# A change to a kernel

A Trainium2 kernel in Tile. Each change is traced through the code before it is run; then its result is given, and at the end why.

## The inputs

From the reference program:

~~~python
D_MODEL = 1024
BATCH = 1
SEQ = 1024
DEPTH = 2
CTX_LEN = 256
GRID_W = 64
N_MIXERS = 3
EPS = 1e-6
D_FF = 4 * D_MODEL
ATTN_HEADS = 8
ATTN_HD = D_MODEL // ATTN_HEADS // 2
ATTN_VD = 2 * ATTN_HD
QK_COLS = ATTN_HEADS * 2 * ATTN_HD
V_COLS = ATTN_HEADS * ATTN_VD
Q_BLOCK = 128
ROPE_BASE = 10000.0
S5_GROUP = 16
S5_GROUPS = D_MODEL // S5_GROUP
S5_STATE = 64
S5_CHUNK = 128
LRU_BW = 256
LRU_WIDTH = ((4 * D_MODEL // 3 + LRU_BW - 1) // LRU_BW) * LRU_BW
LRU_BLOCKS = LRU_WIDTH // LRU_BW
LRU_C = 8.0
CONV_W = 4
CONV_LEFT = 2
kernel_name = "hybrid_diffattn_s5_rglru_ctxprefix"
~~~

The reference program's inputs, by name, type and shape:

~~~text
x: float32 [1, 1024, 1024]
c: float32 [1, 1024]
ctx: float32 [1, 256, 1024]
c_ctx: float32 [1024]
ada_w: float32 [2, 1024, 6144]
ada_b: float32 [2, 6144]
norm_g: float32 [2, 4, 1024]
mlp_w1: float32 [2, 1024, 4096]
mlp_w2: float32 [2, 4096, 1024]
attn_w_qkv: float32 [1, 1024, 3072]
attn_w_o: float32 [1, 1024, 1024]
attn_lambda: float32 [1, 4, 64]
attn_subln: float32 [1, 128]
s5_a_re: float32 [1, 2, 64, 64]
s5_a_im: float32 [1, 2, 64, 64]
s5_b_re: float32 [1, 2, 64, 64, 16]
s5_b_im: float32 [1, 2, 64, 64, 16]
s5_c_re: float32 [1, 2, 64, 16, 64]
s5_c_im: float32 [1, 2, 64, 16, 64]
s5_log_dt: float32 [1, 2, 64]
s5_d: float32 [1, 1024]
s5_w_glu: float32 [1, 1024, 2048]
lru_w_in: float32 [0, 1024, 3072]
lru_conv_w: float32 [0, 4, 1536]
lru_conv_b: float32 [0, 1536]
lru_w_gate: float32 [0, 2, 2, 6, 256, 256]
lru_b_gate: float32 [0, 2, 2, 1536]
lru_a_param: float32 [0, 2, 1536]
lru_w_out: float32 [0, 1536, 1024]
~~~

## The kernel

This version passes the check below. Parts that the changes do not touch are left out, as marked.

~~~python
import numpy as np
import concourse.bass as bass
import concourse.tile as tile
from concourse import mybir
F32 = mybir.dt.float32
F32R = mybir.dt.float32r
I32 = mybir.dt.int32
AF = mybir.ActivationFunctionType
ALU = mybir.AluOpType
AX = mybir.AxisListType
KB = 256
EPS = 1e-6
# ... lines 13 to 46 left out
class Ring:
    def __init__(self, items):
        self.items, self.i = list(items), -1
    def next(self):
        self.i += 1
        return self.items[self.i % len(self.items)]
class Prog:
    def __init__(self, tc, I, out, dbg=None, stop=None):
        self.tc, self.nc, self.I, self.out = tc, tc.nc, I, out
        self.dbg = dbg or (lambda name, ap: None)
        self.stop = stop
        self.bg, self.epi, self.epi_at = [], [], 0
    def dma(self, out, in_):
        return self.nc.sync.dma_start(out=out, in_=in_)
    @staticmethod
    def view(t, off, dims):
        o = int(off * KB)
        return shaped(t[:, o : o + int(np.prod(dims))], dims)
# ... lines 65 to 68 left out
    def hv(self, off, *dims):
        return self.view(self.H, off, dims)
    def wv(self, off, *dims):
        return self.view(self.W, off, dims)
    def bank(self, i, n=512):
        return self.PS[:, i * 512 : i * 512 + n]
    def step(self, n=1):
        while n and self.bg:
            try:
                next(self.bg[0])
                n -= 1
            except StopIteration:
                self.bg.pop(0)
    def drain(self):
        while self.bg:
            self.step()
    def stages(self, fns, gap=None):
        at = max([self.epi_at] + [at + len(f) for at, f in self.epi]) if gap is None else self.epi_at
        self.epi.append((at, list(fns)))
        self.epi_at = at + (gap or 1)
    def advance(self, n=1000):
        while n and self.epi:
            i = min(range(len(self.epi)), key=lambda j: self.epi[j][0])
            at, fns = self.epi[i]
            fns.pop(0)()
            self.epi[i] = (at + 1, fns)
            if not fns:
                self.epi.pop(i)
            n -= 1
    def mm3(self, out, ah, al, bh, bl, first, last, **kw):
# ... lines 99 to 101 left out
        mm(out, al, bh, start=False, stop=last, **kw)
    def split(self, hi, lo, src, lo_eng=None):
        self.nc.scalar.activation(hi, src, AF.Copy)
        (lo_eng or self.nc.vector).tensor_tensor(lo, src, hi.bitcast(F32), ALU.subtract)
# ... lines 106 to 115 left out
    def setup(self):
        nc, I = self.nc, self.I
        c = self.cst
        self.ident = c.tile([128, 128], F32, name="ident")
        self.dma(self.ident, I["ident"])
# ... lines 121 to 126 left out
        rows, rows2, rows3 = self.fv(0, 128), self.fv(0.5, 128)[0:96], self.fv(1, 128)[0:64]
# ... lines 128 to 136 left out
        self.dma(rows[0:8, :], I["c"].rearrange("o (k p) -> (o k) p", p=128))
        self.dma(rows[8:16, :], I["c_ctx"].rearrange("(k p) -> k p", p=128))
        b = self.misc.next()
        nc.tensor.transpose(b[:, 0:16], rows[0:16, :], self.ident[0:16, 0:16])
# ... lines 141 to 144 left out
        self.raw = Ring([self.wv(4 * i, 1024) for i in range(4)] + [self.f0(24.5 + 4 * i, 1024) for i in range(4)])
        self.xs = Ring([self.f0(8.5 + 8 * i, 2, 1024) for i in range(4)] + [self.fv(0, 2, 1024)])
        self.x0 = self.x_load(0, nc.scalar)
        self.quarter0 = [self.ada_quarter_load(0, seg, 0) for seg in (1, 0)]
        self.dma(rows2, I["ada_b"].rearrange("l (s p) -> (l s) p", p=128))
# ... lines 150 to 154 left out
        self.dma(rows3, I["norm_g"].rearrange("l s (k p) -> (l s k) p", p=128))
# ... lines 156 to 158 left out
    def ada(self, l, seg, acc):
        return self.ada_steps(l, seg, acc, self.raw)
    def ada_load(self, w, l, seg, k):
        self.dma(w, self.I["ada_w"][l, 128 * k : 128 * k + 128, 1024 * seg : 1024 * seg + 1024])
    def ada_product(self, w, k, acc):
        for j in range(4):
            self.nc.tensor.matmul(
                acc[32 * j : 32 * j + 32, 0:256], self.scT[:, 2 * k : 2 * k + 32], w[:, 256 * j : 256 * j + 256],
                start=k == 0, stop=k == 7)
    def ada_steps(self, l, seg, acc, raw):
        for k in range(8):
            w = raw.next()
            self.ada_load(w, l, seg, k)
            self.ada_product(w, k, acc)
# ... lines 173 to 188 stand in the diff
    def ada_cols(self, l, seg, acc):
        nc, t = self.nc, self.adat
        for h in range(2):
            nc.tensor.transpose(acc[:, 128 * h : 128 * h + 128], t[:, 128 * h : 128 * h + 128], self.ident)
        m = self.modc[:, l, seg]
        mv = m.rearrange("p m (j h) -> p m j h", h=2)
        nc.vector.tensor_tensor(mv, acc[:, 0:256].rearrange("p (h j r) -> p r j h", h=2, j=4)[:, 0:2], mv, ALU.add)
        if seg in (1, 4):
            nc.vector.tensor_scalar(m, m, 1.0, None, ALU.add)
        if seg in (1, 2, 4, 5):
            g = self.ng[:, l, {1: 0, 2: 1, 4: 2, 5: 3}[seg]]
            nc.vector.tensor_tensor(m, m, bcast(g, 1, 2), ALU.mult)
    def ada_quarter_load(self, l, seg, q):
        ws = [shaped(self.raw.next(), (4, 256)) for _ in range(2)]
        c0 = 1024 * seg + 256 * q
        for i, w in enumerate(ws):
            self.dma(w, self.I["ada_w"][l].rearrange("(k p) n -> p k n", p=128)[:, 4 * i : 4 * i + 4, c0 : c0 + 256])
        return ws
    def ada_quarter(self, ws, l, seg, q, acc):
        nc = self.nc
        for k in range(8):
            for j in range(2):
                nc.tensor.matmul(acc[32 * j : 32 * j + 32, 0:128], self.scT[:, 2 * k : 2 * k + 32],
                                 ws[k // 4][:, k % 4, 128 * j : 128 * j + 128], start=k == 0, stop=k == 7)
        t = self.adat[0:64, 128 * seg : 128 * seg + 128]
        nc.vector.tensor_copy(t, acc[0:64, 0:128])
        nc.tensor.transpose(acc[:, 0:64], t, self.ident[0:64, 0:64])
        m = self.modc[:, l, seg, :, 2 * q : 2 * q + 2]
        nc.vector.tensor_tensor(m, acc[:, 0:64].rearrange("p (j r) -> p r j", j=2)[:, 0:2], m, ALU.add)
        if seg == 1:
            nc.vector.tensor_scalar(m, m, 1.0, None, ALU.add)
            nc.vector.tensor_tensor(m, m, bcast(self.ng[:, l, 0, 2 * q : 2 * q + 2], 1, 2), ALU.mult)
    def ada_half_load(self, ws, l, seg, half):
        c0 = 1024 * seg + 512 * half
        for kk, w in enumerate(ws):
            self.dma(w, self.I["ada_w"][l].rearrange("(k p) n -> p k n", p=128)[:, 2 * kk : 2 * kk + 2, c0 : c0 + 512])
    def ada_half_products(self, ws, l, seg, half, acc):
        nc = self.nc
        for k in range(8):
            for j in range(4):
                nc.tensor.matmul(acc[32 * j : 32 * j + 32], self.scT[:, 2 * k : 2 * k + 32],
                                 ws[k // 2][:, k % 2, 128 * j : 128 * j + 128], start=k == 0, stop=k == 7)
# ... lines 231 to 233 left out
        m = self.modc[:, l, seg, :, 4 * half : 4 * half + 4]
        nc.vector.tensor_tensor(m, acc.rearrange("p (j r) -> p r j", j=4)[:, 0:2], m, ALU.add)
        if seg in (1, 4):
            nc.vector.tensor_scalar(m, m, 1.0, None, ALU.add)
        if seg in (1, 2, 4, 5):
            g = self.ng[:, l, {1: 0, 2: 1, 4: 2, 5: 3}[seg], 4 * half : 4 * half + 4]
            nc.vector.tensor_tensor(m, m, bcast(g, 1, 2), ALU.mult)
    def rows_out(self, l, acc):
        nc = self.nc
        nc.tensor.transpose(acc[0:96, 0:128], self.modc[:, l].rearrange("p s m k -> p (s m k)"), self.ident)
        t = self.adat[0:96, 0:128]
        nc.vector.tensor_copy(t, acc[0:96, 0:128])
        self.dma(self.rowd[l].rearrange("s m (k p) -> (s m k) p", p=128), t)
        yield
    def row_bc(self, dst, l, seg, m):
        self.dma(dst, self.rowd[l, seg, m].partition_broadcast(128))
    def tile_dma(self, dram, i, slot, store=False):
# ... lines 251 to 254 left out
        for sh in range(4):
            s = slot[32 * sh : 32 * sh + 32]
# ... lines 257 to 260 left out
    def pair_dma(self, dram, pair, slot, eng=None):
# ... lines 262 to 264 left out
        for sh in range(4):
            (eng or self.nc.sync).dma_start(out=slot[32 * sh : 32 * sh + 32].rearrange("p a b -> p (a b)"), in_=src[sh])
# ... lines 267 to 272 left out
    def to_feature(self, tiles, A, B, hi, lo, banks, tmps, k, eng=None, act=False, whole=False):
# ... lines 274 to 276 left out
        for i, t in enumerate(tiles):
# ... lines 278 to 287 left out
    def x_load(self, g, eng=None):
        xs = [self.xs.next() for _ in self.PAIRS[g]]
# ... lines 290 to 293 left out
        tiles = []
# ... lines 295 to 300 left out
    def phase_v(self):
        nc, I = self.nc, self.I
        tmps = [Ring([v(o, 512), v(o + 2, 512)]) for v, o in ((self.fv, 0), (self.wv, 12), (self.wv, 12))]
        self.hT = self.hgroups()
        A, B = self.modc[:, 0, 1], self.modc[:, 0, 0]
# ... lines 306 to 311 left out
        def load(ring, nb, order=range(4)):
            raws = [ring.next() for _ in order]
# ... lines 314 to 334 left out
        tiles = [self.v_norm(self.x0)]
        acc = self.bank(5)
# ... lines 337 to 340 left out
        self.raw = Ring([self.wv(4 * i, 1024) for i in range(3)])
        self.bg = [self.interleave([self.ada(0, seg, acc) for seg in (2, 3, 4)] + [self.rows_out(0, acc)],
                                   [self.s5_prep()])]
# ... lines 344 to 355 left out
        raws = load(Ring([self.f0(32.5, 1024), self.f0(36.5, 1024)]), 1, (3, 2))
# ... lines 357 to 377 left out
        for _ in queries:
            pass
    def proj_weights(self, h, T):
        wq = self.I["attn_w_qkv"][0].rearrange("(k p) n -> p k n", p=128)
        raw = shaped(self.raw.next(), (8, 128))
# ... lines 383 to 420 left out
    def lam_setup(self):
        nc, I = self.nc, self.I
# ... lines 423 to 436 left out
        self.dma(st[:, 7:8], I["attn_subln"].rearrange("o e -> e o"))
# ... lines 438 to 442 left out
    def scores(self, u, Q, K):
        mm = self.nc.tensor.matmul
        def tiles(qs, *parts):
            for n, (i, j) in enumerate(self.TERMS):
                for c, k0, k1, o in parts:
                    rows = slice(64 * c, 64 * c + 64)
                    mm(self.PS[:, o : o + k1 - k0], Q[rows, i, qs], K[j][rows, k0:k1], start=n == 0, stop=n == 2)
# ... lines 450 to 501 left out
    def w_evac(self, tb, hi, lo, direct):
        nc = self.nc
        if direct:
            nc.scalar.activation(hi, tb, AF.Copy)
            nc.vector.tensor_tensor(lo, tb, hi.bitcast(F32), ALU.subtract)
        else:
# ... lines 508 to 511 left out
            nc.gpsimd.tensor_tensor(lo, t, hi.bitcast(F32), ALU.subtract)
# ... lines 513 to 516 left out
    def b_start(self):
        self.rq, self.rs, self.rc = self.fv(0, 512), self.fv(2, 512), self.fv(4, 512)
        self.cosT, self.sinT = self.wv(8, 1024), self.wv(12, 1024)
        self.raw = Ring([self.wv(0, 1024), self.wv(4, 1024)])
# ... lines 521 to 524 left out
        self.dma(self.cosT, self.I["cos_t"])
        self.dma(self.sinT, self.I["sin_t"])
        post = []
        for split, T in zip(splits, (1, 0)):
            split(0)
            wt = split(1)
            for g in (2, 0, 1):
                products, rest = self.proj_group(0, T, g, wt)
                for f in products:
                    f()
                for f in post:
                    f()
                rest[0]()
                post = rest[2:]
# ... lines 539 to 544 stand in the diff
        p1 = self.view(self.F1, 10, (1280,))
        self.wraw = Ring([self.view(self.F1, 15 + 2 * i, (512,)) for i in range(3)])
        o = self.fv(6, 256)
        sq = self.adat
        self.raw = Ring([self.wv(0, 1024)])
        Kr = Ring([self.view(self.R1, 5 * i, (1280,)) for i in range(4)])
        Vr = Ring([self.rv(36 + 5 * i, 10, 128) for i in range(3)] + [self.view(self.R1, 20, (10, 128))])
# ... lines 552 to 568 left out
        def values(h, pair):
            V = loaded[h, "v"]
            last = 2 if pair == 0 else 10
            for kt in range(last):
                self.mm3(pb[:, 0:256], V[0][:, kt], V[1][:, kt], self.wT[0][:, kt], self.wT[1][:, kt],
                         kt == 0, kt == last - 1)
# ... lines 575 to 591 left out
        nob, nrb = self.wv(4, 256), self.wv(5, 256)
        nhi, nlo = self.wv(6, 256).bitcast(F32R), self.wv(7, 256).bitcast(F32R)
# ... lines 594 to 603 left out
        def norm_pair(h, pair):
# ... lines 605 to 607 left out
            for j, t in enumerate((nhi, nlo)):
                self.dma(self.on[h, j, :, 256 * pair : 256 * pair + 256], t.bitcast(F32))
        cols7 = ((2, 0), (0, 0), (0, 256), (1, 0), (1, 256))
        buf6 = [(nob, nrb), (self.wv(6, 256), self.wv(7, 256))]
# ... lines 612 to 638 left out
        wsums, wt6 = Ring([self.wv(0, 512), self.wv(2, 512)]), []
        wregs = [(self.view(t, x, (2, 512)), self.view(t, x + 4, (2, 512))) for t, x in ((self.R1, 0), (self.R, 8), (self.R, 36))]
        wraw6 = [shaped(self.wv(x, 1024), (2, 512)) for x in (0, 8, 12)]
        def wload6(j):
            wo = self.I["attn_w_o"][0].rearrange("(k p) n -> p k n", p=128)
# ... lines 644 to 679 left out
        prev, todo, sums, post, tail, run7 = None, [], [], [], [], []
        split = self.proj_weights(1, 1)
        split(0)
        wts = {1: split(1)}
        def next_post():
            f = post.pop(0) if post else None
            if f:
                f()
        ready = []
# ... lines 689 to 694 stand in the diff
                front = n < 72
                groups = []
                pv = todo.pop(0)[1:] if todo and todo[0][0] == n else None
                late = pv and pv[1]
                parts = 3 if prev and prev[1] else 1 if prev else 0
                if front and n - 6 >= 9 and (n - 6) % 9 < 5 and (n - 6) // 9 < 7:
                    for x in {0: (0, 1), 4: ()}.get((n - 6) % 9, ((n - 6) % 9 + 1,)):
# ... lines 702 to 704 left out
                if front:
# ... lines 706 to 717 left out
                    if h < 7:
                        groups = [self.proj_group(h + 1, *a, wts[a[0]], self.bank(4) if u == 0 and i == 0 else None)
                                  for i, a in enumerate(self.AHEAD.get(u, ()))]
# ... lines 721 to 736 left out
                fills = [[], [], []]
                if h >= 7 and groups:
                    fills = [groups[0][0][i : i + 2] for i in (0, 2, 4)]
                elif groups:
                    fills = [groups[-1][0][i:j] for i, j in (((0, 4), (4, 8), (8, 8)) if u == 3 else ((0, 3), (3, 6), (6, 8)))]
                if h < 7 and u in (2, 5, 7):
# ... lines 743 to 748 stand in the diff
                    if part < parts:
                        tb = pb[:, 256:512] if part == 1 else self.bank(7 if part == 2 and not groups else 5)
                        t = self.w_part(prev[1], prev[2], part, tb)
                        ready.append((*t, part == 0))
                    if not late or part == 2:
                        evac()
# ... lines 755 to 762 left out
                    if part == 0:
                        todo7, run7 = run7, []
                        for f in todo7:
                            f.pop(0)()
                            if f:
                                run7.append(f)
                    if part == (2 if n < 73 else 0):
                        while sums and sums[0][0] <= n:
                            sums.pop(0)[1]()
                    for f in fills[part]:
                        f()
                if pv:
                    pair_out(*pv)
                    sums.append((n + 1, lambda a=pv: pair_sums(*a)))
                    if pv[0] == 7:
                        tail.append((n + 1, pv[1]))
# ... lines 779 to 789 left out
                if front and u % 2 == 0:
                    todo.append((n + 2, h, pair))
# ... lines 792 to 801 left out
                if n == 72:
                    self.raw = Ring([self.wv(8, 1024), self.wv(12, 1024)])
# ... lines 804 to 814 left out
                if tail and tail[0][0] == n:
                    run7.append(list(norm7(tail.pop(0)[1])))
# ... lines 817 to 837 left out
    def s5_prep(self):
        nc, I = self.nc, self.I
        v = nc.vector
        tt, ts = v.tensor_tensor, v.tensor_scalar
        fv = self.f0
        sm = Ring([fv( 0.25 * i, 64) for i in range(18)])
        flat = lambda n: I[n][0].rearrange("d g p -> (d g) p")
# ... lines 845 to 847 left out
        self.dma(ld[:, 0:1], I["s5_log_dt"].rearrange("o d g -> (d g) o"))
# ... lines 849 to 869 left out
        for _ in range(2):
# ... lines 871 to 916 left out
        r1, T, tmp = fv(8.5, 16, 2, 64), fv(16.5, 128, 32), fv(6.5, 8, 64)
# ... lines 918 to 958 left out
        T = fv(23.5, 128, 34)
# ... lines 960 to 991 left out
    def s5_tables(self, o, w, acc):
        nc, I = self.nc, self.I
        v, tt = nc.vector, nc.vector.tensor_tensor
# ... lines 995 to 1021 left out
        def transposes(i):
# ... lines 1023 to 1027 left out
            X = shaped(self.recd[q % 16][:, 768 * d : 768 * d + 768], (4, 192))
# ... lines 1029 to 1097 left out
    def wo_load(self, kk, nb):
        raw = shaped(self.raw.next(), (2, 512))
# ... lines 1100 to 1102 left out
    def phase_c(self):
        nc, I = self.nc, self.I
# ... lines 1105 to 1110 left out
        A, B = self.modc[:, 0, 4], self.modc[:, 0, 3]
# ... lines 1112 to 1144 left out
        raws = self.wo_raws
        for nb in range(2):
            wt = []
            for kk in range(4):
# ... lines 1149 to 1151 left out
                raw, hi, lo = raws.pop(0) if raws else self.wo_load(kk, nb), wr.next(), wr.next()
# ... lines 1153 to 1173 left out
    def second_group(self, feature, tmps, off, last=False):
        raw = {}
        def one(k):
            raw[k] = feature(k, tmps)
        def sums(k):
            tt, b11 = self.nc.vector.tensor_tensor, [t[:, k].bitcast(F32) for t in self.hT[0]]
# ... lines 1180 to 1187 left out
            if last:
                b21 = [t[:, k + 4].bitcast(F32) for t in self.hT[0]]
# ... lines 1190 to 1194 left out
    def blocks(self):
        B = {}
# ... lines 1197 to 1202 left out
    def last_sum(self, B, tmps):
        tt = self.nc.vector.tensor_tensor
        for k in range(4):
            t = tmps.next()
            b21, t2 = ([x[:, k].bitcast(F32) for x in B[n]] for n in ("B21", "T2"))
# ... lines 1208 to 1215 left out
    def halves(self, src, slot):
        self.split(slot[:, 0], slot[:, 1], src)
        return slot
    def load1(self, l, f, ring):
        w1 = self.I["mlp_w1"][l].rearrange("(k p) n -> p k n", p=128)
        raws = [ring.next() for _ in range(2)]
        for c, r in enumerate(raws):
            self.dma(shaped(r, (4, 128)), w1[:, 4 * c : 4 * c + 4, 128 * f : 128 * f + 128])
        return raws
# ... lines 1225 to 1230 left out
    def pair_weights(self, raws, put, s, blocks_first, alone=False):
        tt = self.nc.vector.tensor_tensor
        (a11, a12), (a21, a22) = raws
        w = {} if alone else {"A11": put(a11)}
        if blocks_first:
            w["A12"], w["A21"], w["A22"] = put(a12), put(a21), put(a22)
        tt(s, a21, a22, ALU.add)
        w["S1"] = put(s)
        tt(a21, a11, a21, ALU.subtract)
        tt(a11, s, a11, ALU.subtract)
        w["S2"] = put(a11)
        tt(s, a12, a11, ALU.subtract)
        w["S4"], w["S3"] = put(s), put(a21)
        if alone:
            w["A22"] = put(a22)
        elif not blocks_first:
            w["A12"], w["A22"] = put(a12), put(a22)
        return w
    def pair_products(self, w, B, mb, tmps, emit, act=False):
        nc = self.nc
        banks = {n: mb.next() for n in "PQR"}
        kept = dict(zip(("A11", "S1", "S2"), tmps))
        sums = {"S4": ("S2", 0, 1), "S3": ("S1", 1, 1), "A12": ("A11", 0, 0)}
        alone = "P1" in w
        for n, x, bank in self.PRODUCTS:
            b = banks[bank]
            if alone and n == "A11":
                for j in range(2):
                    nc.tensor.matmul(b, self.identr, w["P1"][:, j], start=j == 0, stop=j == 1, skip_group_check=True)
                continue
            if alone and n == "A12":
                continue
            self.product(b, w[n], B[x], n in ("A11", "S1", "A12"), True, skip_group_check=True)
# ... lines 1264 to 1277 left out
    def load2(self, l, f, r, h, lo):
        self.dma(r, self.I["mlp_w2"][l, 128 * f : 128 * f + 128])
        self.split(h, lo, r)
        return h, lo
    def down(self, y, acc, hid, w, first, parts=1):
        nc = self.nc
        for nb in range(2):
            n = slice(512 * nb, 512 * nb + 512)
            for j, (h, lo) in enumerate(hid):
# ... lines 1287 to 1296 left out
    def mlp0_head(self):
        B = self.B = self.blocks()
        raw, ring = Ring([self.wv(8 + 2 * i, 512) for i in range(4)]), Ring([self.rv(48 + 4 * i, 2, 512) for i in range(4)])
        mb = Ring([self.bank(i) for i in (4, 7, 0, 1, 2, 3)])
        tmps = Ring([self.fv(32 + 2 * i, 512) for i in range(4)])
        for gs in ((2, 0), (1,)):
            if 1 in gs:
                self.advance()
            for f in range(self.HEAD):
                w = [self.halves(r, ring.next()) for r in self.load1(0, f, raw)]
# ... lines 1307 to 1312 left out
                    self.advance(2)
        self.last_sum(B, tmps)
    KINDS = ("A11", "S1", "S2", "S4", "S3", "A12", "A22")
    CONV = 8
    def mlp0_up(self):
        B, fu = self.B, lambda off, *dims: self.view(self.FU, off, dims)
# ... lines 1319 to 1350 stand in the diff
                                  lambda src: self.halves(src, ring.next()), fu(27.5, 512), True)
            A = fu(10 * (p % 2), 2, 2, 640)
            for j in range(2):
                b = mb.next()[:, 0:256]
                self.conventional(b, (w[f"A{j + 1}1"], w[f"A{j + 1}2"]), B, 2)
                c = A[:, j, :, 512:640]
                self.square(c, b.rearrange("p (g c) -> p g c", g=2))
                if conv:
                    self.dma(self.hidd[2][2 * p + j].rearrange("p (g c) -> p g c", g=2), c)
# ... lines 1360 to 1366 stand in the diff
                else:
                    a = A[:, j, gr]
                    if (j, gr) != (0, 1):
                        store({(0, 0): "A11", (1, 0): "A12", (1, 1): "A22"}[j, gr], p, a)
                    while later:
                        later.pop(0)()
                    if (j, gr) == (1, 1):
                        def s1(p=p, A=A, t=st.next()):
                            s1.t = t
                            tt(t, A[:, 0, 1], A[:, 1, 1], ALU.add)
                            store("S1", p, t)
                        emit.s1 = s1
                        later.append(s1)
                    elif (j, gr) == (0, 0):
                        def s23(p=p, A=A, t=st.next(), s1=emit.s1):
                            tt(A[:, 0, 1], A[:, 0, 0], A[:, 0, 1], ALU.subtract)
                            store("S3", p, A[:, 0, 1])
                            tt(t, s1.t, A[:, 0, 0], ALU.subtract)
                            store("S2", p, t)
                        emit.t2 = s23.__defaults__[2]
                        later.append(s23)
                    elif (j, gr) == (1, 0):
                        def s4(p=p, A=A, t=st.next(), t2=emit.t2):
# ... lines 1390 to 1396 stand in the diff
        while later:
            later.pop(0)()
        self.drain()
    def mlp0_start(self):
        h = lambda off, n: self.hv(off, n)
        rd = lambda off, n: self.view(self.RD, off, (n,))
        self.w2a = [(h(x, 1024), h(x + 4, 1024)) for x in (0, 16, 64, 72)]
        self.w2b = [(rd(24 + 8 * j, 1024), rd(28 + 8 * j, 1024)) for j in range(4)]
# ... lines 1405 to 1411 stand in the diff
        self.w2 = {}
        n = (16 - self.CONV // 2) // 2
        first, rest = range(n), range(n, 2 * n)
        self.segs = []
        for x, y in (("A11", "A12"), ("S2", "S4"), ("S3", "S1")):
            self.segs += [(x, first), (y, first), (x, rest), (y, rest)]
# ... lines 1418 to 1432 stand in the diff
        for i in range(3):
            self.op_load(i)
        self.op_prepare()
    def op_load(self, i):
        if i >= len(self.ops):
            return
        (k, q), r = self.ops[i], self.oraw[i]
        self.dma(r[:, 0:640], self.Hd[self.KINDS.index(k)][q])
        src = {"S1": (0, 0), "S3": (0, 1), "S2": (1, 1), "A22": (1, 0)}.get(k)
        if src:
            b = self.Td[q, src[0]]
            h = src[1]
        else:
            f = self.CONV + 2 * q + (k != "A11")
            b = self.I["mlp_w2"][0, 128 * f : 128 * f + 128]
            h = int(k == "S4")
        self.dma(r[:, 640:1152], b[:, 512 * h : 512 * h + 512])
    def op_prepare(self):
        while self.ready < len(self.ops):
            i = self.ready
            if any(x is self.slot[i] for x in self.busy):
                return
            self.split(self.slot[i][:, 0:1152], self.slot[i][:, 1152:2304], self.oraw[i])
            self.busy.append(self.slot[i])
            self.op_load(i + 3)
            self.ready += 1
    def op_product(self, b, i, t, first, last):
        assert i < self.ready
        hi, lo = self.slot[i][:, 0:1152], self.slot[i][:, 1152:2304]
        tk = slice(128 * t, 128 * t + 128)
        self.mm3(b, hi[:, tk], lo[:, tk], hi[:, 640:1152], lo[:, 640:1152], first, last, skip_group_check=True)
# ... lines 1464 to 1468 left out
    def mlp0_blocks(self):
        X, Y = [self.bank(i) for i in (4, 5, 6, 7, 0)], Ring([self.bank(i) for i in (1, 2)])
# ... lines 1471 to 1473 left out
        into = {"A11": ("11",), "A12": ("11",), "S2": ("12",), "S4": ("12",), "S1": ("12", "22"), "S3": ("22",), "A22": ("21",)}
        seen, i, u = set(), 0, 0
        tail = [lambda j=j: self.load_w2(6, j) for j in range(4)]
        tail += [lambda g=g, j=j: self.load_hid(6, g, j) for g in (2, 0, 1) for j in range(4)]
        def out(k, t, b):
            for n in into[k]:
                self.op_out(C[n][t], b, (n, t) not in seen)
# ... lines 1481 to 1491 stand in the diff
                    for t in range(5):
                        self.op_product(X[t], i, t, i == 0, q == 2 * len(self.segs[0][1]) - 1)
                        if q == 2 * len(self.segs[0][1]) - 1:
                            out(k, t, X[t])
                    self.busy = [x for x in self.busy if x is not self.slot[i]]
                    i += 1
                    unit()
                    u += 1
            else:
                n = len(r)
                for t in range(5):
                    b = Y.next()
                    for j in range(n):
                        self.op_product(b, i + j, t, j == 0, j == n - 1)
                        if t == 4:
                            self.busy = [x for x in self.busy if x is not self.slot[i + j]]
# ... lines 1508 to 1511 left out
        for f in tail:
            f()
    def load_w2(self, q, j):
        bufs = self.w2b if q == 6 else self.w2a
        self.w2.setdefault(q, []).append(self.load2(0, 4 * (q - 6) + j, self.wraw2.next(), *bufs[j]))
    def hid_at(self, q, g):
        if (q, g) == (7, 0):
            return [(self.view(self.RD, 4 * j, (512,)), self.view(self.RD, 4 * j + 2, (512,))) for j in range(4)]
        return self.hid[0 if (q, g) == (7, 1) else g]
    def load_hid(self, q, g, j=None):
        for j in range(4) if j is None else (j,):
# ... lines 1523 to 1526 left out
    def mlp0_group(self, q, g, after):
        for n, i in enumerate(self.G_TILES[g]):
# ... lines 1529 to 1553 left out
    def mlp0_rows(self, m):
        rows = [self.wv(12, 1024)] + [self.view(self.RW, 4 * i, (1024,)) for i in range(2)] if m else [self.wv(x, 1024) for x in (0, 4, 8)]
        for t, (l, seg) in zip(rows, ((0, 5), (1, 1), (1, 0))):
            self.row_bc(t, l, seg, m)
        self.m0rows = rows
# ... lines 1559 to 1564 left out
    def m0_buffers(self, i):
        u, rd = lambda x: self.view(self.U, x, (1024,)), lambda x: self.view(self.RD, x, (1024,)).bitcast(F32)
        if 4 <= i < 8:
            w = {4: lambda: u(52), 5: lambda: u(56), 6: lambda: self.wv(12, 1024), 7: lambda: u(48)}[i]()
            return self.hv((32, 36, 48, 52)[i - 4], 1024).bitcast(F32), w
        x = {8: lambda: rd(16), 9: lambda: rd(20), 0: lambda: rd(16), 1: lambda: rd(20)}
# ... lines 1571 to 1578 left out
    def m0_tile(self, i):
        nc = self.nc
        v, pool = nc.vector, nc.gpsimd
        G, A, B = self.m0rows
# ... lines 1583 to 1613 left out
    def s5(self):
        nc = self.nc
        v, act, pool, mm = nc.vector, nc.scalar, nc.gpsimd, nc.tensor.matmul
        U = self.u_view()
# ... lines 1618 to 1628 left out
        slots = []
# ... lines 1630 to 1654 left out
        def inputs(n, d):
            X = slots[n % 2][0] if n else shaped(x_first, (2, 4, 192))
# ... lines 1657 to 1689 left out
        def outputs(n):
            X, W1, T, W2, _ = slots[n % 2]
# ... lines 1692 to 1787 left out
    def glu(self):
        nc, I = self.nc, self.I
# ... lines 1790 to 1792 left out
        for _ in self.rows_out(1, self.bank(3)):
# ... lines 1794 to 1798 left out
        self.raw = Ring([self.wv(4 * i, 1024) for i in range(4)])
        self.hT = self.gT
        spare = [self.hv(64 + 4 * i, 1024).bitcast(F32) for i in range(4)]
        for g in range(2):
            for nb in range(4):
                wt = []
                for kk in range(4):
                    raw, hi, lo = self.raw.next(), wr.next(), wr.next()
# ... lines 1807 to 1826 left out
    def glu_done(self, g, y1, G, xs, tmps, tb):
        nc = self.nc
        A, B = self.modc[:, 1, 4, 0], self.modc[:, 1, 3, 0]
# ... lines 1830 to 1843 left out
        tiles = range(4 * g, 4 * g + 4)
# ... lines 1845 to 1851 left out
        self.second_group(feature, Ring([self.fv(x, 512) for x in (40, 36, 38, 32, 34)]), 0, True)
    RUNS = ((0, True), (1, True), (0, False), (1, False), (0, False), (1, True), (0, False))
    ALONE = 8
    def mlp1_up(self):
        nc = self.nc
        slots = [self.rv(x, 2, 512) for x in (56, 60, 64, 68, 72, 48, 52)] + [self.hv(64 + 4 * i, 2, 512) for i in range(4)]
# ... lines 1858 to 1864 left out
        B = self.blocks()
# ... lines 1866 to 1902 left out
        B = self.blocks()
# ... lines 1904 to 1923 left out
        self.slots = Ring([self.hv(64 + 4 * i, 2, 512) for i in range(4)] + [self.hv(4 * i, 2, 512) for i in range(16)])
        self.araw, self.braw = (Ring([self.wv(x + o, 512) for x in (0, 4, 8, 12)]) for o in (0, 2))
        self.ops, self.raws = {}, {}
# ... lines 1927 to 1934 left out
    def mlp1_load(self, s):
        n, fp = divmod(s, 16)
# ... lines 1937 to 1947 left out
        self.raws[s] = a, b
    def mlp1_prep(self, s):
        n, fp = divmod(s, 16)
        a, b = self.raws.pop(s)
        tt = self.nc.gpsimd.tensor_tensor
# ... lines 1953 to 1961 left out
        self.ops[s] = self.halves(a, self.slots.next()), self.halves(b, self.slots.next())
    def mlp1_down(self):
        nc = self.nc
        v, act = nc.vector, nc.scalar
        self.K = [[self.view(k, 2 * j, (512,)) for j in range(16)] for k in (self.K1, self.K3)]
        C = [self.view(self.F5, 4 * i, (1024,)) for i in range(8)]
        lo, hi = slice(0, 512), slice(512, 1024)
        self.slots.items += [self.view(self.R5, 12 + 4 * i, (2, 512)) for i in range(2)]
        self.end = [self.view(self.R5, 4 * i, (1024,)).bitcast(F32) for i in range(3)]
        self.xs = Ring(self.end[1:])
        def products(s, t):
            n, fp = divmod(s, 16)
            a, w = self.ops[s]
            bank, new = self.RUNS[n]
            tk = slice(128 * t, 128 * t + 128)
            self.mm3(self.sets[bank][t], a[:, 0, tk], a[:, 1, tk], w[:, 0], w[:, 1], new and fp == 0, fp == 15,
# ... lines 1978 to 1985 left out
        for s in range(112):
            n, fp = divmod(s, 16)
# ... lines 1988 to 1997 left out
            if n < 6 or fp < 8:
                for t in range(4):
                    products(s, t)
                    if fp == 15:
                        evac(n, t)
            if n == 6 and fp in (0, 2, 4, 6):
                self.mlp1_done(fp // 2, C[fp // 2], None)
        for t in range(4):
            self.mlp1_done(4 + t, C[4 + t], self.sets[0][t], lambda t=t: [products(104 + q, t) for q in range(8)])
    def mlp1_done(self, t, y, b, late=None):
# ... lines 2008 to 2016 left out
        first = y[:, hs[0]] if b is None else b
# ... lines 2018 to 2031 left out
    def run(self):
        tc = self.tc
        pool = lambda name, **kw: tc.tile_pool(name=name, bufs=1, reuse_waits="tile", **kw)
        with pool("cst") as self.cst, pool("psp", space=bass.MemoryType.PSUM) as psp, \
# ... lines 2036 to 2047 left out
            self.hidd = [dt(f"hidd{g}", self.CONV, 128, n) for g, n in enumerate(self.G_TOK)]
            self.Hd = [dt(f"Hd{i}", 16 - self.CONV // 2, 128, 640) for i in range(7)]
            self.Td = dt("Td", 16 - self.CONV // 2, 2, 128, 1024)
            self.Ad = [dt(f"Ad{i}", 16, 128, 512) for i in range(7)]
            self.phd, self.ptd = dt("phd", 128, 128), drp.tile([128, 13 * KB], I32, name="ptd")
# ... lines 2053 to 2056 left out
            self.H = hp.tile([128, 80 * KB], F32R, name="H")
            self.W = hp.tile([128, 16 * KB], F32, name="W")
            self.raw = Ring([self.wv(4 * i, 1024) for i in range(4)])
            self.misc = Ring([self.bank(i) for i in range(6, 8)])
            with pool("r0") as rp, pool("fc") as cp:
                self.R, self.F = rp.tile([128, 59 * KB], F32R, name="R0"), cp.tile([128, 8 * KB], F32, name="FC")
                with pool("f0") as fp:
                    self.F0 = fp.tile([128, 41 * KB], F32, name="F0")
                    self.f0 = lambda off, *dims: self.view(self.F0, off, dims)
# ... lines 2066 to 2073 stand in the diff
                        self.dbg(f"oT{g}{j}", self.oT[g][j].bitcast(F32))
                if self.stop == "B":
                    return
            with pool("rt") as rp:
                self.R = rp.tile([128, 64 * KB], F32R, name="RT")
                with pool("f2") as fp:
                    self.F = fp.tile([128, 56 * KB], F32, name="F2")
# ... lines 2081 to 2086 left out
                with pool("r3") as rp, pool("fu") as fp:
                    self.R3, self.FU = rp.tile([128, 20 * KB], F32R, name="R3"), fp.tile([128, 38 * KB], F32, name="FU")
                    self.mlp0_up()
            with pool("fd", side="right") as fp:
                self.F = fp.tile([128, 56 * KB], F32, name="FD")
                with pool("rd") as rp:
                    self.RW, self.RD = rp.tile([128, 10 * KB], F32, name="RW"), rp.tile([128, 56 * KB], F32R, name="RD")
                    self.mlp0_start()
                    self.mlp0_down()
                with pool("u") as up:
                    self.U = up.tile([128, 62 * KB], F32, name="U")
# ... lines 2098 to 2104 left out
            with pool("r4") as rp, pool("f4") as fp:
                self.R, self.F = rp.tile([128, 76 * KB], F32R, name="R4"), fp.tile([128, 46 * KB], F32, name="F4")
# ... lines 2107 to 2111 left out
            with pool("k1") as k1, pool("k3") as k3, pool("f5") as fp, pool("r5") as rp:
                self.K1, self.K3 = k1.tile([128, 32 * KB], F32, name="K1"), k3.tile([128, 32 * KB], F32, name="K3")
                self.F5, self.R5 = fp.tile([128, 32 * KB], F32, name="F5"), rp.tile([128, 20 * KB], F32R, name="R5")
                self.mlp1_down()
    @staticmethod
    def interleave(a, b):
        q = [list(a), list(b)]
        while q[0] or q[1]:
            for x in q:
                while x:
                    try:
                        next(x[0])
                        yield
                        break
                    except StopIteration:
                        x.pop(0)
INS = ["x", "c", "ctx", "c_ctx", "ada_w", "ada_b", "norm_g", "mlp_w1", "mlp_w2", "attn_w_qkv", "attn_w_o",
# ... lines 2129 to 2144 left out
~~~

## The check

Each version is built for the chip and then run in the instruction-level simulator with its race detector on. The run must end, and the outputs must be finite and agree with the reference within bounds. A version can fail by a data race, a semaphore race, a deadlock, NaN or inf, wrong values, a read of memory that it has not written, or a refusal by the build. The simulator fills memory that was never written with NaN and refuses most reads of bytes that still belong to an earlier tile. Tile gives a tile its slot at its first write; tiles of one tag take their slots in the order in which the code first writes them, while other ready work may be reordered; a deadlock over slots is found when the kernel is built.

## Change 1, to the kernel above

~~~diff
--- before.py
+++ after.py
@@ -173,16 +173,22 @@
             yield
         self.ada_end(l, seg, acc)
         yield
-    def ada_late(self, l, seg, acc):
-        w = self.raw.next()
-        self.ada_load(w, l, seg, 0)
-        for k in range(8):
+    def ada_late(self, l, segs, acc):
+        steps = [(seg, k) for seg in segs for k in range(8)]
+        ws = []
+        for i in range(2):
+            ws.append(self.raw.next())
+            self.ada_load(ws[i], l, *steps[i])
+        for i, (seg, k) in enumerate(steps):
             yield
             yield
-            self.ada_product(w, k, acc)
-            if k < 7:
-                self.ada_load(w, l, seg, k + 1)
-        self.ada_end(l, seg, acc)
+            self.ada_product(ws[i], k, acc)
+            if i + 2 < len(steps):
+                ws.append(self.raw.next())
+                self.ada_load(ws[i + 2], l, *steps[i + 2])
+            if k == 7:
+                yield
+                self.ada_end(l, seg, acc)
     def ada_end(self, l, seg, acc):
         self.nc.vector.tensor_copy(self.adat, acc[:, 0:256])
         self.ada_cols(l, seg, acc)
@@ -539,6 +545,30 @@
                 yield
         for f in post:
             f()
+    def t_load(self, m):
+        p, c, rows = self.CONV // 2 + m // 2, m % 2, self.trows[m % 2]
+        for j in range(2):
+            d = self.I["mlp_w2"][0, 128 * (2 * p + j) : 128 * (2 * p + j) + 128].rearrange("p (h n) -> p h n", h=2)
+            self.dma(rows[j], d[:, :, 256 * c : 256 * c + 256])
+    def t_event(self, n):
+        m, e = n // 2, n % 2
+        last = 2 * (16 - self.CONV // 2)
+        g = self.nc.gpsimd.tensor_tensor
+        if e == 0 and 0 < m <= last:
+            p, c, rows = self.CONV // 2 + (m - 1) // 2, (m - 1) % 2, self.trows[(m - 1) % 2]
+            for j in range(2):
+                d = self.Td[p - self.CONV // 2, j].rearrange("p (h n) -> p h n", h=2)
+                self.dma(d[:, :, 256 * c : 256 * c + 256], rows[j])
+        if m < last:
+            (b11, b12), (b21, b22) = ((r[:, 0], r[:, 1]) for r in self.trows[m % 2])
+            if e == 0:
+                g(b11, b12, b11, ALU.subtract)
+                g(b12, b22, b12, ALU.subtract)
+            else:
+                g(b22, b22, b11, ALU.subtract)
+                g(b21, b21, b22, ALU.subtract)
+                if 0 < m < last - 1:
+                    self.t_load(m + 1)
     def phase_b(self):
         nc, mm = self.nc, self.nc.tensor.matmul
         p0 = Ring([self.view(self.F1, 5 * i, (1280,)) for i in range(2)])
@@ -689,6 +719,8 @@
         def evac():
             while ready:
                 self.w_evac(*ready.pop(0))
+        self.t_load(0)
+        self.t_load(1)
         with self.manual():
             for n in range(72 + 5):
                 h, u = units[n] if n < 72 else (8, 9)
@@ -743,6 +775,7 @@
                     for f in fills[0]:
                         f()
                     fills = fills[1:] + [[]]
+                self.t_event(n)
                 if pv:
                     values(*pv)
                 for part in range(3):
@@ -1319,32 +1352,14 @@
         raw = Ring([self.wv(2 * i, 512) for i in range(8)])
         ring = Ring([self.rv(48 + 4 * i, 2, 512) for i in range(4)] + [self.view(self.R3, 4 * i, (2, 512)) for i in range(5)])
         acc, mb = self.bank(3), Ring([self.bank(i) for i in (0, 1, 2, 4, 5, 6, 7)])
-        self.raw = Ring([fu(29.5, 1024)])
-        self.bg = [self.ada_late(0, 5, acc), self.rows_out(0, acc)] + [self.ada_late(1, seg, acc) for seg in (0, 1)]
+        self.raw = Ring([fu(x, 1024) for x in (29.5, 33.5)])
+        self.bg = [self.ada_late(0, (5,), acc), self.rows_out(0, acc), self.ada_late(1, (0, 1), acc)]
         self.bg.append(self.rows_out(1, acc))
         st = Ring([fu(20 + 2.5 * i, 640) for i in range(3)])
-        rows = fu(33.5, 2, 256), fu(35.5, 2, 256)
-        tt, g = self.nc.vector.tensor_tensor, self.nc.gpsimd.tensor_tensor
+        tt = self.nc.vector.tensor_tensor
         later = []
         def store(n, p, t):
             self.nc.scalar.dma_start(out=self.Hd[self.KINDS.index(n)][p - self.CONV // 2], in_=t)
-        def row_sums():
-            (b11, b12), (b21, b22) = ((r[:, 0], r[:, 1]) for r in rows)
-            g(b11, b12, b11, ALU.subtract)
-            g(b12, b22, b12, ALU.subtract)
-            g(b22, b22, b11, ALU.subtract)
-            g(b21, b21, b22, ALU.subtract)
-        def rows_store(p, c):
-            for j in range(2):
-                d = self.Td[p - self.CONV // 2, j].rearrange("p (h n) -> p h n", h=2)
-                self.nc.scalar.dma_start(out=d[:, :, 256 * c : 256 * c + 256], in_=rows[j])
-        def rows_load(p, c):
-            for j in range(2):
-                d = self.I["mlp_w2"][0, 128 * (2 * p + j) : 128 * (2 * p + j) + 128].rearrange("p (h n) -> p h n", h=2)
-                self.dma(rows[j], d[:, :, 256 * c : 256 * c + 256])
-        def row_event(p, e):
-            if p < 15:
-                (lambda: rows_load(p + 1, e // 3), row_sums, lambda: rows_store(p + 1, e // 3))[e % 3]()
         for p in range(self.HEAD // 2, 16):
             conv = 2 * p < self.CONV
             w = self.pair_weights([self.load1(0, 2 * p + j, raw) for j in range(2)],
@@ -1360,7 +1375,6 @@
                 self.step()
                 while later:
                     later.pop(0)()
-                row_event(p, j)
             def emit(j, gr, t):
                 if conv:
                     self.hid_out(2 * p + j, gr, t)
@@ -1390,7 +1404,6 @@
                             tt(t, A[:, 1, 0], t2, ALU.subtract)
                             store("S4", p, t)
                         later.append(s4)
-                row_event(p, {(0, 1): 2, (1, 1): 3, (0, 0): 4, (1, 0): 5}[j, gr])
                 self.step()
             x = lambda j, gr: A[:, j, gr, 0:512]
             self.pair_products(w, B, mb, [x(0, 0), x(1, 1), x(0, 1), x(1, 0)], emit, True)
@@ -1405,7 +1418,7 @@
         self.hid = [[(h(x, 512), h(x + 2, 512)) for x in xs] for xs in ((8, 12, 24, 28), (32, 36, 48, 52))]
         self.hid.append([(h(x, 256), h(x + 1, 256)) for x in (40, 42, 44, 46)])
         self.hraw = Ring([self.hv(56 + 2 * i, 512).bitcast(F32) for i in range(3)])
-        self.wraw2 = Ring([self.wv(8 + 4 * i, 1024) for i in range(2)])
+        self.wraw2 = Ring([self.wv(8 + 4 * i, 1024) for i in range(2)] + [self.view(self.RW, 4.5 * i, (1024,)) for i in range(2)])
         self.yacc = [self.fv(4 * i, 1024) for i in range(10)]
         self.yb = Ring([self.PS[:, x : x + 1024] for x in (2048, 3072, 0)])
         self.bg = [self.s5_phases(40), self.s5_tables(40, 0, self.bank(3))]
@@ -1418,15 +1431,18 @@
         self.segs.append(("A22", range(2 * n)))
         self.ops = [(k, q) for k, r in self.segs for q in r]
         slots = [h(71, 2304), rd(0, 2304), rd(9, 2304), h(62, 2304)] + [rd(9 * i, 2304) for i in range(2, 6)]
-        ends = [slots[i] for i in (1, 2, 3, 0)]
         slots += [h(x, 2304) for x in (17, 8, 26, 35, 44, 53)]
+        n0 = len(self.ops) - 2 * n
+        self.slot = [slots[i % 14] for i in range(n0)] + [slots[(3, 0, 1)[i % 3]] for i in range(2 * n)]
+        self.slot[n0 - 6 :n0] = [slots[i] for i in (10, 11, 12, 13, 5, 6)]
         raws = [self.wv(8, 1152)] + [self.view(self.RW, 4.5 * i, (1152,)) for i in range(2)]
-        spare, self.oraw = h(0, 1152).bitcast(F32), []
-        n0 = len(self.ops) - 2 * n
-        self.slot = [slots[i % 14] if i < n0 else ends[i % 4] for i in range(len(self.ops))]
-        last = raws + [spare]
-        for k, q in self.ops:
-            r = next(x for x in last if x is not spare or k in ("S1", "S2", "S3", "A22"))
+        spare, ends = h(0, 1152).bitcast(F32), [rd(9 + 4.5 * i, 1152).bitcast(F32) for i in range(3)]
+        self.oraw, last = [], raws + [spare]
+        for i, (k, q) in enumerate(self.ops):
+            if k == "A22":
+                self.oraw.append(([spare] + ends)[i % 4])
+                continue
+            r = next(x for x in last if x is not spare or k in ("S1", "S2", "S3"))
             last = [x for x in last if x is not r] + [r]
             self.oraw.append(r)
         self.busy, self.ready = [], 0
@@ -1481,11 +1497,11 @@
                 seen.add((n, t))
         def unit():
             self.op_prepare()
-            if self.ops[min(i, len(self.ops) - 1)][0] == "A22" and self.ready == len(self.ops):
-                for _ in range(3):
-                    if tail:
-                        tail.pop(0)()
-            self.step(2 if u % 4 == 0 else 1)
+            if i > len(self.ops) - 2 * len(self.segs[0][1]):
+                for f in tail[:2]:
+                    f()
+                del tail[:2]
+            self.step(1 + u % 2)
         for k, r in self.segs:
             if k in ("A11", "S2", "S3", "A22"):
                 for q in r:
@@ -2066,8 +2082,10 @@
                     self.setup()
                     self.lam_setup()
                     self.phase_v()
-                with pool("r1") as rp, pool("f1") as fp:
+                with pool("r1") as rp, pool("f1") as fp, pool("tw") as tp:
                     self.R1, self.F1 = rp.tile([128, 25 * KB], F32R, name="R1"), fp.tile([128, 21 * KB], F32, name="F1")
+                    self.trows = [[self.view(tp.tile([128, 4 * KB], F32, name=f"tw{i}"), 2 * j, (2, 256)) for j in range(2)]
+                                  for i in range(2)]
                     self.phase_b()
                 for g in range(3):
                     for j in range(2):
~~~

### Trace

1. Hunks in order.
 - `ada_late`: takes a tuple of segments, keeps two weight buffers from `self.raw`, and yields once more before `ada_end`.
 - `t_load`/`t_event`: new. They use `self.trows`, `mlp_w2` and `Td`, with GpSimd subtractions.
 - `phase_b`: two loads before the loop and `t_event(n)` per trip, n = 0..76.
 - `mlp0_up`: `self.raw` becomes FU 29.5 and 33.5; the `row_sums` family is removed.
 - `mlp0_start`: `wraw2` gains RW 0 and RW 4.5; `slot` and `oraw` are reassigned for the last 18 ops.
 - `unit`: tail condition, two tail items per unit, and `step(1 + u % 2)`.
 - `run`: pool `tw`, two 4 KiB tiles.

2. Does `tw` fit? KB is 256 fp32, so one unit is 1024 bytes. In phase b: H 80 + W 16 + R0 59 + FC 8 + R1 25 + F1 21 + tw 8 = 217 units, 222208 bytes. The `r4`/`f4` point, untouched, holds 80 + 16 + 76 + 46 = 218 units, 223232 bytes, beside the same `cst`. The new peak is 1 KiB below one that already builds. The tiles have separate names, `tw0` and `tw1`, as tiles in `cst` do. Space is settled.

3. The `t_event` loop. `last = 2 * (16 - 4)` = 24.
 - n=0, 1 (m=0): sums on `trows[0]`, loaded by `t_load(0)`; `0 < m` stops a load.
 - n=2 (m=1, e=0): stores item 0 from `trows[0]` into Td[0], c=0, then begins sums on `trows[1]`. n=3 ends them and issues `t_load(2)` into `trows[0]`, after its store in code order.
 - n=24 (m=12): stores item 11 (p=9, c=1) from `trows[1]`; n=25 loads 13 into `trows[1]`.
 - n=45 (m=22): loads 23. n=47: `0 < 23 < 23` is false. n=48: stores item 23 (p=15, c=1), with no sums.
 Items 0..23 are each loaded, summed and stored once, which fills Td[0..11].

4. Can a reload overtake the store it follows? Both are DMAs on the SP queue, and the Trainium skill's DMA page says the same queue does not order two DMAs; completion semaphores must. Here all access is to Tile tiles, so the write-after-read on `trows` gets its wait from Tile. The later read, `b = self.Td[q, src[0]]`, is ordered the same way, because `Td` is made by `dt` like `Hd`, which was already written and read across phases. The scalar-queue stores that went with `rows_store` are replaced by SP-queue ones, tracked in the same way.

5. Values and operands: b11 = b12−b11, b12 = b22−b12, b22 = b22−b11, b21 = b21−b22, the removed order exactly. All are fp32 in SBUF, legal for GpSimd. Views of (2, 256) at offsets 0 and 2 KiB end at the tile's 4 KiB.

6. `ada_late`, one segment: loads steps 0 and 1; at step i the product reads `ws[i]`, then step i+2 goes into the ring's next buffer, which is the one just read. Eight `next()` calls leave the ring even. With (0, 1), i=7 multiplies, loads step 9, yields, and `ada_end` reads `acc` before product i=8 with `start` true is issued. Could `rows_out(0)` overtake `ada_end(0,5)`? `step` pops a generator only on StopIteration, after `ada_end` has run. Anything remaining goes in `self.drain()`. Any other caller of `ada_late` would be in lines left out.

7. FU space: A uses 0..20, `st` 20..27.5, the scratch 27.5..29.5, the ring 29.5..33.5 and 33.5..37.5, within 38. The removed `rows` held 33.5..37.5, so nothing else printed has a claim there.

8. Slots. n=6, 84 ops, n0=72. S3 rest is ops 60..65 in slots 4..9; S1 rest is 66..71 in 10, 11, 12, 13, 5, 6; A22 is 72..83 cycling 3, 0, 1. Does the assert `i < self.ready` hold? Slots 10..13 were last held by ops 52..55; slot 5 is freed by op 61 and slot 6 by op 62. After op 62 `op_prepare` reaches 72, 73, 74 (slots 3, 0, 1, last used by 59, 56, 57) and stops at 75. So 66..71 are ready before the S1 block. Op 72 frees slot 3 for 75, op 73 frees slot 0 for 76, and so on to 83.

9. `oraw`. Ops 48..71 cycle spare, r2, r0, r1; op 68 has spare, and 72 takes `([spare] + ends)[0]`, loaded after 69 is split. A22 cycles four buffers with three ahead, so `op_load(i + 3)` never hits an unsplit one. The suspicion: `ends` cover RD 9..22.5, on top of slot 2 (RD 9..18) and slot 4 (RD 18..27). Slot 2's last user is op 58, slot 4's is op 60. The first `ends` load, op 73's, comes at the preparation of 70, which `any(x is self.slot[i] for x in self.busy)` holds until op 61 has been multiplied. RD 18 is loaded when 72 is prepared, after op 62. Every old reader precedes them.

10. Tail. `i > 84 - 12` fires first at i=73. Then `load_w2(6, 0..1)` writes RD 24..40, and at i=74 RD 40..56: slots 5 and 6 ended with op 71, and A22 occupies RD 0..9 with raws to 22.5. `wraw2` uses W 8..16 and RW 0..8.5, whose raw users (ops up to 71) are all split. Hidden activations go to H 8..62; A22 lives in H 62..80 and H 0..4.5. Sixteen items take eight of twelve units; `del tail[:2]` rebinds nothing.

11. Could a `load_w2(7, j)` in RW destroy rows of `mlp0_rows(1)`? That call fills W 12 together with RW 0 and RW 4, and W 12 was already in the old ring for q=7; an order harmful to RW would have harmed W 12 too. The calls themselves are left out.

12. `step(1 + u % 2)` only advances the background list sooner; its PSUM bank 3 is outside X (4, 5, 6, 7, 0) and Y (1, 2).

13. No fault follows from the printed lines. The riskiest access is the A22 raw loads over slots 2 and 4; the busy test on slots 5 and 6 closes it. The forecast is that the version passes, with residual doubt over unprinted users of RW.

Verdict before the run: it passes the check (chance of passing: 82 in 100).

### Result

The version deadlocked.

~~~text
DeadlockException: Deadlock detected!
Tile tw0_1845 (needed by I-1862, InstDMACopy from kernel.py::60) is waiting for a slot of tag 'tw0' (without tag= or offset=, a tile's tag is its name) of pool 'tw' (bufs=1); all of that tag's slots are held by tw0_1844.
Tile tw1_1847 (needed by I-1864, InstDMACopy from kernel.py::60) is waiting for a slot of tag 'tw1' (without tag= or offset=, a tile's tag is its name) of pool 'tw' (bufs=1); all of that tag's slots are held by tw1_1846.
If the tiles on a line above must be live at the same time, raise bufs= for their tag or give some of them another tag.
  line 2159, in kernel: with tile.TileContext(nc, **TILE_KW) as tc:
~~~

## Trying a fix

The message says that `tw0_1845` waits for the slot of `tw0` that `tw0_1844` holds, and `tw1_1847` for that of `tw1` held by `tw1_1846`, with `bufs=1`. Four tiles exist where two were meant. In the added `self.trows` lines, `tp.tile(...)` stands inside the comprehension over `j`, so each `i` creates two tiles of one name. `t_load(0)` first writes `rows[0]`, then `rows[1]` through `dma` at line 60, which is the blocked copy. The first tile cannot be released, since `t_event` still reads both halves together. Step 2 counted two tiles and missed this. A repair can create one 4 KiB tile per `i` and take both views from it. Raising `bufs` would double the space and leave half of each tile unused. No other printed tile call has this slip.

~~~diff
--- before.py
+++ after.py
@@ -2085,6 +2085,6 @@
                 with pool("r1") as rp, pool("f1") as fp, pool("tw") as tp:
                     self.R1, self.F1 = rp.tile([128, 25 * KB], F32R, name="R1"), fp.tile([128, 21 * KB], F32, name="F1")
-                    self.trows = [[self.view(tp.tile([128, 4 * KB], F32, name=f"tw{i}"), 2 * j, (2, 256)) for j in range(2)]
-                                  for i in range(2)]
+                    tws = [tp.tile([128, 4 * KB], F32, name=f"tw{i}") for i in range(2)]
+                    self.trows = [[self.view(t, 2 * j, (2, 256)) for j in range(2)] for t in tws]
                     self.phase_b()
                 for g in range(3):
~~~

Each tag now has exactly one tile, so no second tile waits for its slot. The views cover 0..2 and 2..4 KiB of that tile, and the pool stays at 8 KiB per partition. The halves now share a tile, whose overlaps Tile orders by access. The deadlock stopped the build early, so the new slot and raw-buffer order in the down projection is still untested; its recount over ops 60 to 83 shows no overlap, which favours a pass. Chance of passing: 86 in 100.

The patched version passed the check.

The run confirms that the deadlock is gone and that the rest of the change passes together with this patch; no hunk was tested alone, so the slot and raw-buffer order is not proven separately. The patched version was not run on a chip. The patch cures the fault for the check by making the two intended tiles. It adds no wait beyond those of the planned buffers and gives up no part of the change.

## Why change 1 failed

The rule comes from the message: without `tag=` or `offset=`, "a tile's tag is its name", and the code's `pool` gives `bufs=1`, so each name has one slot. A tile keeps it until its last accessor has run. For the first tile of `tw0` that is the store of item 22 at n=46, and for the first tile of `tw1` the store of item 23 at n=48. Long before either comes `g(b12, b22, b12, ALU.subtract)`, which writes the tile that holds the slot and also reads `b22` from the tile still waiting. Before the change, `rows` were two views of the one tile `FU`, so no slot was contended.

On a chip. The build stops while the instructions are being ordered, so no program exists and nothing reaches a chip.

The trace in hindsight. Step 1 recorded "pool `tw`, two 4 KiB tiles", and step 2 settled it with "The tiles have separate names, `tw0` and `tw1`". Both took the count from `range(2)` over i and left the inner `for j in range(2)` unrun. Counting its calls by name against `bufs=1` would have shown the fault before any run.

Step 5 treated the offsets 0 and 2 KiB as halves of one tile; each view lay in a different tile. Step 3 built on "loaded by `t_load(0)`", although the second row of that load could not be placed. Step 2's 8 units for `tw` are right, but in the failing version only because same-named tiles share a slot.

Step 10 leaves out slots 4 and 7, which `load_w2` also overwrites; by the trace's own counting, their last operations are 60 and 63, before the tail begins. Two small slips had no part in the failure. Step 1 says that `oraw` is reassigned for the last 18 ops, but only nine of the twelve `A22` ops get other raw buffers. Step 12 says that `step(1 + u % 2)` only advances the background sooner, but at u = 0 it takes one step where the old line took two. Step 13 carried the error into the verdict.

To carry over. When a change creates tiles inside a comprehension or loop, count the `tile()` calls at each nesting level and group them by tag against `bufs`; the tag is the name when neither `tag=` nor `offset=` is given. If more SBUF or PSUM tiles of one tag must be live at the same time than `bufs` gives slots, whether for one instruction or for a chain of them, the build will deadlock over the slot.
